# A change to a kernel

A Trainium2 kernel in raw Bass. Each change is traced through the code before it is run; then its result is given, and at the end why.

## The inputs

From the reference program:

~~~python
D_MODEL = 1024
BATCH = 1
SEQ = 512
DEPTH = 1
CHUNK = 64
Q_BLOCK = 128
PLE_DIM = 256
D_MIX = D_MODEL
D_ATTN = D_MIX // 2
D_CONV = D_MIX - D_ATTN
N_HEADS_A = 4
HEAD_DIM_V = D_ATTN // N_HEADS_A
HEAD_DIM_QK = HEAD_DIM_V // 2
CONV_WIDTH = 3
N_IN_PARTS = 8
D_IN = 4 * D_ATTN + 4 * D_CONV
EPS = 1e-6
SUBLN_EPS = 1e-5
DEPTH_2 = 2
N_MIXERS = 2
FOURIER_GROUPS = 4
FOURIER_GROUP_DIM = D_MODEL // FOURIER_GROUPS
RET_HEADS = 4
RET_QK_DIM = D_MODEL // RET_HEADS
RET_V_DIM = 2 * RET_QK_DIM
RET_CHUNK = 128
ROPE_BASE = 10000.0
D_FF = -(-8 * D_MODEL // (3 * 256)) * 256
_drawn_inputs = setup_inputs
def setup_inputs(seed=0):
    out = dict(first_inputs(seed))
    for name, value in second_inputs(seed + 1).items():
        if name != "x":
            out[name + "_2"] = value
    return out
def setup_inputs(seed=0):
    import zlib
    import numpy as np
    out = dict(_drawn_inputs(seed))
    spreads = {}
    factors = {'lambda_k1': 4.164,
     'lambda_q2': 4.39,
     'subln_gain': 6.354,
     'post_norm_gain': 4.275,
     'ple_norm_gain': 7.597,
     'b_ada_2': 5.312,
     'norm_mix_g_2': 44.333,
     'norm_ffn_g_2': 8.0,
     'final_norm_g_2': 8.049,
     'b_ada_final_2': 4.289}
    for name, (base, spread) in spreads.items():
        noise = np.random.default_rng([zlib.crc32(name.encode()), seed]).standard_normal(out[name].shape)
        drawn = base * np.exp(spread * noise) if base else spread * noise
        out[name] = __import__('jax').numpy.asarray(drawn.astype(out[name].dtype))
    for name, factor in factors.items():
        out[name] = (out[name] * factor).astype(out[name].dtype)
    return out
~~~

## The kernel

This version passes the check below. Parts that the changes do not touch are left out, as marked.

~~~python
import concourse.bass as bass
from concourse import mybir
from contextlib import ExitStack
P = 128
S = 512
D = 1024
KD = D // P
NH = 4
FF = 2816
FT = FF // P
NF = S // 2 + 2
HALF = (12, FT - 12)
TB = S // P
RING = 4
# ... lines 15 to 76 left out
AUX = {}
# ... lines 78 to 81 left out
    AUX[_name] = _c
# ... lines 83 to 96 left out
def build(nc, W, ADA, XT, PT, COLS, DIST, ROPE, DECAY, OUT):
# ... lines 98 to 100 left out
    with ctx:
        def sb(name, shape, dt=fp32):
            return ctx.enter_context(nc.sbuf_tensor(name, shape, dt))
        def sem(name):
            return ctx.enter_context(nc.semaphore(name))
# ... lines 106 to 108 left out
        ada_raw = sb("ada_raw", [P, ADA_RING, 1024])
        ada_acc = sb("ada_acc", [P, 1024])
        X = sb("X", [P, KD, S])
        a_hi = sb("a_hi", [P, KD, S], f32r)
        a_lo = sb("a_lo", [P, KD, S], f32r)
        b_hi = sb("b_hi", [P, 12, S], f32r)
        b_lo = sb("b_lo", [P, 12, S], f32r)
        sq = sb("sq", [P, 2, S])
        sqsum = sb("sqsum", [P, S])
# ... lines 118 to 124 stand in the diff
        rcol = sb("rcol", [P, TB])
        shift_hl = sb("shift_hl", [P, KD, 2], f32r)
        corr = sb("corr", [P, 2 * NH])
        scr = sb("scr", [P, 9216])
        banks = ctx.enter_context(nc.psum_tensor("banks", [P, 8, 512], fp32))
        aux = banks[:, 7, :]
# ... lines 131 to 168 left out
        raw_in = [sem(f"raw_in{s}") for s in range(RING)]
        whi = sem("whi")
        wlo = sem("wlo")
        w_used = sem("w_used")
        ada_in = [sem(f"ada_in{s}") for s in range(ADA_RING)]
        ada_sum = sem("ada_sum")
        x_in = [sem(f"x_in{m}") for m in range(KD)]
        first_in, first_hi, rest_in = sem("first_in"), sem("first_hi"), sem("rest_in")
        cols_in, p_in, dist_in, rope_in, dec_in = (
            sem(n) for n in ("cols_in", "p_in", "dist_in", "rope_in", "dec_in"))
        const = sem("const")
        link_s = sem("dve_link")
        tile_ready, raw_ready, z_ready = sem("tile_ready"), sem("raw_ready"), sem("z_ready")
        pre_sum = sem("pre_sum")
        bank_read = [sem(f"bank_read{b}") for b in range(7)]
        aux_ready, aux_free = sem("aux_ready"), sem("aux_free")
        sq_ready, sq_added, r_ready = sem("sq_ready"), sem("sq_added"), sem("r_ready")
        xg_s = sem("xg_s")
        h_ready, h_hi, a_ready = sem("h_ready"), sem("h_hi"), sem("a_ready")
        lam_in, lam_e = sem("lam_in"), sem("lam_e")
        za_t, sc_ready, sc_read, nm_ready, ex_ready, w_ready = (
            sem(n) for n in ("za_t", "sc_ready", "sc_read", "nm_ready", "ex_ready", "w_ready"))
        v_hi, wt_hi, pv_ready, o_copied, o_sq, o_r, o_out, mix_hi, mix_ready = (
# ... lines 192 to 197 stand in the diff
            sem(n) for n in ("gt_s", "xh", "xl", "shift_hi", "shift_ready"))
        z_hi, f_low, f_sum, f_hi, f_ready = (sem(n) for n in ("z_hi", "f_low", "f_sum", "f_hi", "f_ready"))
        half_ready, half_read, half_sq, half_sum, full_sum, half_stats, half_ln, half_r = (
            sem(n) for n in ("half_ready", "half_read", "half_sq", "half_sum", "full_sum", "half_stats", "half_ln",
                             "half_r"))
        half_h, half_hi, half_a, half_scaled, half_done, fin = (
            sem(n) for n in ("half_h", "half_hi", "half_a", "half_scaled", "half_done", "fin"))
        hid_t, hid_hi, hid_ready = (sem(n) for n in ("hid_t", "hid_hi", "hid_ready"))
        x_scaled, x_done = sem("x_scaled"), sem("x_done")
        rot, rot_hi, rot_ready, v_mean, vv_hi, v_ready, gg_t, pd, pd_hi, y_sq, y_qs, y_r, y_f, y_hi, y_ready = (
            sem(n) for n in ("rot", "rot_hi", "rot_ready", "v_mean", "vv_hi", "v_ready", "gg_t", "pd", "pd_hi",
                             "y_sq", "y_qs", "y_r", "y_f", "y_hi", "y_ready"))
        out_done = sem("out_done")
# ... lines 211 to 216 left out
        def key_row(s):
            return slice(7 * P, 8 * P) if s == 3 else slice(S * s, S * s + S - P * s)
        NORMS = dict(pre=0, post=1, ple=2, four=3, ffn0=4, rnorm=5, ffn1=6, final=7)
# ... lines 220 to 226 stand in the diff
        def front_of(v, m):
            n = SPLIT[v].index(m)
            return banks[:, front_bank[v][n // 2], n % 2 * HT:(n % 2 + 1) * HT]
# ... lines 230 to 239 left out
        def _(sp):
# ... lines 241 to 302 left out
        def _(pool):
# ... lines 304 to 325 left out
        def _(act):
            act.dma_start(cols[:, early_cols], COLS[:, early_cols]).then_inc(cols_in, 16)
            def split_w(at, c, first=False, free=False):
                if c >= N_CHUNK:
                    return
                act.wait_ge(raw_in[c % RING], at("slot", 16 * (c // RING + 1)))
                if not first and not free:
                    act.wait_ge(w_used, at("chunk", c - RING + 1))
                act.activation(w_hi[:, c % RING, :], w_raw[:, c % RING, :], ACT.Copy).then_inc(whi, 1)
# ... lines 335 to 397 left out
            for m in range(KD):
# ... lines 399 to 401 left out
                if m == 0:
# ... lines 403 to 405 left out
                    act.activation(w_hi[:, 0, HT * 2:], w_raw[:, 0, HT * 2:], ACT.Copy).then_inc(whi, 1)
# ... lines 407 to 415 left out
            act.wait_ge(aux_ready, AUX["pre"] + 1)
            act.activation(RPRE, aux, ACT.Ln, bias=eps6, scale=1.0 / D).then_inc(aux_free, 1)
            act.wait_ge(aux_free, AUX["pre"] + 1)
# ... lines 419 to 427 left out
            def weights_hi(at, b):
                n = (b + 1) * P
                act.wait_ge(aux_ready, at("aux", AUX["body"] + 1 + b + 1))
# ... lines 431 to 435 left out
            with act.Fori(0, NH) as i:
# ... lines 437 to 442 left out
                act.activation(tmp[:, 1, :], banks[:, 3, :], ACT.Tanh, scale=0.5).then_inc(za_t, 1)
                exps(at, 1)
                act.wait_ge(aux_ready, at("aux", AUX["body"] + 1))
                act.activation(b_hi[:, 8, :], aux, ACT.Copy).then_inc(v_hi, 1)
# ... lines 447 to 449 left out
                split_w(at, c0 + 9)
                weights_hi(at, 1)
                exps(at, 3)
                split_w(at, c0 + 10)
                weights_hi(at, 2)
                weights_hi(at, 3)
                act.wait_ge(z_ready, at("two", 2))
                act.activation(tmp[:, 1, :], banks[:, 3, :], ACT.Tanh, scale=0.5).then_inc(zc_t, 1)
# ... lines 458 to 463 stand in the diff
                split_w(at, c0 + 11)
                rsqrt(AUX["body"] + 5, P, eps5, o_r, at)
                act.wait_ge(o_out, at("one", 1))
                act.activation(b_hi[:, bass.ds(i, 1), :].rearrange("p a s -> p (a s)"), tmp[:, 0, :],
                               ACT.Copy).then_inc(mix_hi, 1)
            act.dma_start(PV, PT).then_inc(p_in, 16)
            act.wait_ge(p_in, 16)
            act.activation(b_hi[:, 8:10, :].rearrange("p k s -> p (k s)"), PV, ACT.Copy).then_inc(p_hi, 1)
            c0, t0 = CH["out"], TI["out"]
            for n in range(8):
                if n != 3:
                    split_w(flat, c0 + n + 4)
                if n >= 3:
                    for m in ((0, 1, 2, 3) if n == 3 else (n,)):
                        wait_tile(act, flat, t0 + m)
# ... lines 479 to 484 stand in the diff
                read_out(act.activation(E[:, m, :], banks[:, BANK[t], :], ACT.Copy), t)
            def x_high(m):
# ... lines 487 to 492 stand in the diff
            e_tile(3)
            for m in range(KD):
# ... lines 495 to 497 left out
                if m == 1:
                    split_w(flat, CH["ple"] + 4)
# ... lines 500 to 512 left out
            def gate_post(m):
                act.wait_ge(x_new, KD + m + 1)
                dst = banks[:, BANK[t0 + m], :] if m else sqsum[:, :]
                act.activation(dst, X[:, m, :], ACT.Square).then_inc(sq_ready, 1)
# ... lines 517 to 519 left out
                    ins.then_inc(xh, 1)
                else:
                    read_out(ins, t0)
# ... lines 523 to 528 stand in the diff
                if n == 3:
                    for m in range(4):
                        gate_tile(m)
                        if m == 0:
                            split_w(flat, c0 + n + 4)
# ... lines 534 to 541 left out
            act.wait_ge(aux_ready, AUX["four"] + 1)
            act.activation(rcol[:, :], aux[:, 0:TB], ACT.Ln, bias=eps6, scale=1.0 / D).then_inc(aux_free, 1)
            act.wait_ge(aux_free, AUX["four"] + 1)
            act.activation(rcol[:, :], rcol[:, :], ACT.Exp, scale=-0.5).then_inc(r_ready, 1)
            act.wait_ge(r_ready, NORMS["four"] + 1)
            c0, t1 = CH["dft1"], TI["dft1"]
            for z in range(2 * NH):
# ... lines 549 to 554 left out
                if z == 3:
                    act.wait_ge(aux_ready, AUX["fshift"] + 1)
                    split_w(flat, c0 + 4, free=True)
            c0, t0 = CH["dft2"], TI["dft2"]
            for g in range(NH):
# ... lines 560 to 569 left out
                for n in range(2):
                    act.wait_ge(f_sum, 2 * g + n + 1)
                    act.activation(b_hi[:, 2 * g + n, :], FM[:, 2 * (g % 2) + n, :], ACT.Copy).then_inc(f_hi, 1)
# ... lines 573 to 616 left out
            def keys_queries(at, c, t):
# ... lines 618 to 623 left out
                for n in range(4):
                    act.wait_ge(rot, at("four", n + 1))
                    act.activation(b_hi[:, n, :], RT[:, 1 + 2 * (n % 2), :], ACT.Copy).then_inc(rot_hi, 1)
            def head(at, c, t):
                for n in range(3):
                    split_w(at, c + n + 4)
                for n in range(5):
                    if n < 4:
                        wait_tile(act, at, t + n)
                        if n >= 2:
                            act.wait_ge(v_ready, at("four", n - 1))
                        read_out(act.activation(VR[:, n % 2, :], banks[:, BANK[t + n], :], ACT.Copy,
                                                accum_out=vsum[:, n:n + 1]), t + n)
                    if n:
                        act.wait_ge(v_mean, at("four", n))
# ... lines 639 to 646 left out
                for n in range(4):
                    act.wait_ge(pd, at("four", n + 1))
                    act.activation(b_hi[:, 8 + n, :], tmp[:, n % 2, :], ACT.Copy).then_inc(pd_hi, 1)
                split_w(at, c + 4)
                gate(1, t + 5)
                for n in range(4):
                    wait_read(act, at, t + 6 + n)
                    if n >= 3:
                        act.wait_ge(y_qs, at("three", n - 2))
# ... lines 656 to 669 stand in the diff
            RB = dict(chunk=16, slot=64, tile=28, bank=4, aux=1, four=4, three=3, one=1)
            act.dma_start(DEC, DECAY[0]).then_inc(dec_in, 16)
            keys_queries(flat, CH["ret"], TI["ret"])
            head(flat, CH["ret"] + 4, TI["ret"] + 4)
# ... lines 674 to 706 left out
            act.dma_start(OUT[:, KD - 1, BACK], X[:, KD - 1, BACK]).then_inc(out_done, 16)
        @block.vector
        def _(dve):
            linked = [0]
            def link(ins, at=flat):
                linked[0] += 1
                ins.then_inc(link_s, 1)
                dve.wait_ge(link_s, at("link", linked[0]))
            steps = [0]
            def ada(at=flat, k=1):
                for _ in range(k):
# ... lines 718 to 724 left out
                    else:
                        dve.wait_ge(ada_sum, at("ada", a))
                        ins = dve.scalar_tensor_tensor(out=ada_acc[:, :], in0=src, scalar=cact[:, f:f + 1],
                                                       in1=ada_acc[:, :], op0=ALU.mult, op1=ALU.add)
                    ins.then_inc(ada_sum, 1)
            def ada_out(u, g, at=flat, bank=None):
                dve.wait_ge(aux_ready, at("aux", u + 1))
# ... lines 732 to 736 left out
                if bank is None:
                    dve.tensor_tensor(dst, aux[:, 0:KD], b, ALU.add).then_inc(aux_free, 1)
                    return
                if bank == 6:
                    turned = banks[:, 6:8, :].rearrange("p a (f q) -> p (a f) q", q=P)
                    link(dve.tensor_reduce(ada_col, turned, AX.X, ALU.add), at)
                else:
                    for n, half in enumerate((bank, 7)):
                        turned = banks[:, half, :].rearrange("p (f q) -> p f q", q=P)
                        ins = dve.tensor_reduce(ada_col[:, 4 * n:4 * n + 4], turned, AX.X, ALU.add)
# ... lines 747 to 753 stand in the diff
                    dve.wait_ge(sq_added, added(v) + m - 1)
                dve.tensor_tensor(sqsum[:, :], sqsum[:, :], sq[:, m % 2, :], ALU.add).then_inc(sq_added, 1)
            def gained(name, m, g):
                dve.tensor_scalar(XG[name][:, m, :], X[:, m, :], g(m), None, ALU.mult).then_inc(xg_s, 1)
            def split_tile(v, t0, m, g, part, back):
# ... lines 759 to 765 left out
                ins = dve.scalar_tensor_tensor(out=X[:, m, part], in0=src,
# ... lines 767 to 772 left out
            def split_add(v, m, part, back):
                n = SPLIT_AT[v] + SPLIT[v].index(m) + 1
                if back:
                    dve.wait_ge(sq_ready, 8 * v + m + 1)
                    dve.wait_ge(sq_added, added(v) + m - 1)
                else:
                    dve.wait_ge(half_sq, n)
                    if m == SPLIT[v][0]:
                        dve.wait_ge(sq_added, added(v) + m - 1)
# ... lines 782 to 784 left out
                dve.tensor_tensor(sqsum[:, part], sqsum[:, part], sq[:, m % 2, part], ALU.add).then_inc(done, 1)
# ... lines 786 to 791 left out
            def split_norm(name, v, a, shift, t0, g, gained_by):
                low, full = [half_h, half_hi, half_a], [h_ready, h_hi, a_ready]
                def mult(m, part):
                    base = KH * (a - 1) if part is FRONT else 8 * a
                    up, _, done = low if part is FRONT else full
                    if m >= 2:
                        dve.wait_ge(done, base + m - 1)
                    dve.tensor_tensor(tmp[:, m % 2, part], XG[name][:, m, part], rinv[:, part], ALU.mult).then_inc(up, 1)
                def lo(m, part):
                    base = KH * (a - 1) if part is FRONT else 8 * a
                    _, hi, done = low if part is FRONT else full
                    dve.wait_ge(hi, base + m + 1)
                    dve.scalar_tensor_tensor(out=a_lo[:, m, part], in0=tmp[:, m % 2, part], scalar=shift(m),
                                             in1=a_hi[:, m, part].bitcast(fp32), op0=ALU.add,
                                             op1=ALU.subtract).then_inc(done, 1)
# ... lines 807 to 859 left out
                    if m >= 5 and not lag:
                        add_square(v, m)
# ... lines 862 to 868 stand in the diff
            dve.wait_ge(cols_in, 16)
            def raw_low(m):
                dve.wait_ge(h_hi, m + 1)
                dve.scalar_tensor_tensor(out=a_lo[:, m, :], in0=X[:, m, :], scalar=col("pre", m),
                                         in1=a_hi[:, m, :].bitcast(fp32), op0=ALU.mult,
                                         op1=ALU.subtract).then_inc(a_ready, 1)
# ... lines 875 to 883 left out
            dve.wait_ge(sq_ready, KD)
            dve.wait_ge(sq_added, 6)
            dve.tensor_tensor(sqsum[:, :], sqsum[:, :], sq[:, 1, :], ALU.add).then_inc(pre_sum, 1)
# ... lines 887 to 890 left out
            link(dve.tensor_scalar(gple, col("ple", 0, KD), 0.5, None, ALU.mult))
# ... lines 892 to 899 left out
            A0 = AUX["body"]
# ... lines 901 to 910 left out
            def softmax_b(at, b):
# ... lines 912 to 915 left out
                if b >= 2:
                    dve.wait_ge(aux_ready, at("aux", A0 + 1 + b - 2 + 1))
# ... lines 918 to 920 left out
            def weights_lo(at, b):
# ... lines 922 to 924 left out
                ins = dve.tensor_tensor(query_block(b_lo, b), src, query_block(b_hi, b).bitcast(fp32), ALU.subtract)
                if b == 3:
                    last = key_row(3)
                    ins = dve.tensor_tensor(key_rows(b_lo)[:, last], aux[:, 3 * P:S],
# ... lines 929 to 939 left out
            with dve.Fori(0, NH) as i:
# ... lines 941 to 950 left out
                dve.wait_ge(za_t, at("one", 1))
# ... lines 952 to 954 left out
                dve.wait_ge(v_hi, at("one", 1))
                dve.tensor_tensor(b_lo[:, 8, :], aux, b_hi[:, 8, :].bitcast(fp32), ALU.subtract).then_inc(aux_free, 1)
# ... lines 957 to 979 left out
                link(dve.tensor_tensor(tmp[:, 0, :], tmp[:, 0, :], VB, ALU.mult), at)
# ... lines 981 to 984 left out
                dve.wait_ge(zc_t, at("one", 1))
                read_out(dve.scalar_tensor_tensor(out=sq[:, 1, :], in0=tmp[:, 1, :], scalar=1.0, in1=banks[:, 3, :],
# ... lines 987 to 992 stand in the diff
                dve.scalar_tensor_tensor(out=b_lo[:, bass.ds(i + 4, 1), :].rearrange("p a s -> p (a s)"),
                                         in0=tmp[:, 0, :], scalar=0.5,
                                         in1=b_hi[:, bass.ds(i + 4, 1), :].rearrange("p a s -> p (a s)").bitcast(fp32),
                                         op0=ALU.mult, op1=ALU.subtract).then_inc(mix_ready, 1)
                ada(at, 2)
                dve.wait_ge(o_r, at("one", 1))
                dve.wait_ge(o_copied, at("one", 1))
# ... lines 1000 to 1004 left out
                dve.wait_ge(o_out, at("one", 1))
                dve.tensor_tensor(b_lo[:, bass.ds(i, 1), :].rearrange("p a s -> p (a s)"), tmp[:, 0, :],
                                  b_hi[:, bass.ds(i, 1), :].rearrange("p a s -> p (a s)").bitcast(fp32),
                                  ALU.subtract).then_inc(mix_ready, 1)
# ... lines 1009 to 1014 left out
            dve.tensor_tensor(b_lo[:, 8:10, :].rearrange("p k s -> p (k s)"), PV,
                              b_hi[:, 8:10, :].rearrange("p k s -> p (k s)").bitcast(fp32),
                              ALU.subtract).then_inc(p_ready, 1)
            t0 = TI["out"]
            for n in range(8):
                if n >= 3:
                    for m in ((0, 1, 2, 3) if n == 3 else (n,)):
                        dve.wait_ge(sq_ready, 8 + m + 1)
                        read_out(dve.tensor_copy(MIX[:, m, :], banks[:, BANK[t0 + m], :]), t0 + m)
# ... lines 1024 to 1029 stand in the diff
                                  ALU.subtract).then_inc(xg_ready, 1)
            dve.wait_ge(r_ready, 2)
            for m in range(KD):
                wait_read(dve, flat, t0 + m)
                link(dve.tensor_tensor(tmp[:, m % 2, :], MIX[:, m, :], rinv[:, :], ALU.mult))
                dve.scalar_tensor_tensor(out=X[:, m, :], in0=tmp[:, m % 2, :], scalar=col("post", m), in1=X[:, m, :],
                                         op0=ALU.mult, op1=ALU.add).then_inc(x_new, 1)
                if m:
                    xg_lo(m - 1)
                if m == 2:
                    ada_out(AUX["ada4"], 4)
# ... lines 1041 to 1046 stand in the diff
            scale_columns(1, col("mix", 0, KD), 1)
            for m in range(4, KD):
                wait_read(dve, flat, t1 + m)
# ... lines 1050 to 1053 left out
            dve.scalar_tensor_tensor(out=shift_hl[:, :, 1], in0=mod[:, 0:KD], scalar=float(S),
                                     in1=shift_hl[:, :, 0].bitcast(fp32), op0=ALU.mult,
                                     op1=ALU.subtract).then_inc(shift_ready, 1)
            def xg_low(m):
# ... lines 1058 to 1061 left out
                dve.scalar_tensor_tensor(out=XL[:, m, :], in0=X[:, m, :], scalar=gs[:, KD + m:KD + m + 1],
                                         in1=XH[:, m, :].bitcast(fp32), op0=ALU.mult,
                                         op1=ALU.subtract).then_inc(xl, 1)
            def add_gate_square(m):
                dve.wait_ge(sq_ready, 8 * 3 + m + 1)
# ... lines 1067 to 1082 left out
            dve.wait_ge(r_ready, NORMS["four"] + 1)
            for z in range(2 * NH):
                dve.wait_ge(z_hi, z + 1)
                for h in range(2):
                    half, tt = slice(2 * P * h, 2 * P * (h + 1)), 2 * (z % 2) + h
                    ins = dve.scalar_tensor_tensor(out=a_lo[:, z, half], in0=banks[:, BANK[td + z], half],
# ... lines 1089 to 1091 left out
            dve.wait_ge(aux_ready, AUX["fshift"] + 1)
# ... lines 1093 to 1095 left out
            dve.tensor_reduce(corr[0:1, NH:2 * NH], parts[0:1, :, 2:4], AX.X, ALU.add).then_inc(aux_free, 1)
            dve.wait_ge(aux_free, AUX["fshift"] + 1)
# ... lines 1098 to 1211 left out
            def rotate(at, t):
# ... lines 1213 to 1216 left out
                for n in range(2):
# ... lines 1218 to 1226 left out
                    dve.tensor_tensor(RT[:, 1, :], RT[:, 0, :], RT[:, 1, :], ALU.subtract).then_inc(rot, 1)
# ... lines 1228 to 1230 left out
                    if n:
                        dve.wait_ge(rot_ready, at("four", 2))
# ... lines 1233 to 1236 left out
            def gate(at, n, tt):
                dve.wait_ge(gg_t, at("four", n + 1))
                read_out(dve.scalar_tensor_tensor(out=GG[:, n, :], in0=RT[:, n, :], scalar=1.0,
                                                  in1=banks[:, BANK[tt], :], op0=ALU.add, op1=ALU.mult), tt)
            def head(at, t):
                for n in range(5):
# ... lines 1243 to 1246 left out
                    if n:
                        dve.wait_ge(vv_hi, at("four", n))
                        dve.scalar_tensor_tensor(out=b_lo[:, 3 + n, :], in0=VR[:, (n - 1) % 2, :],
                                                 scalar=vmean[:, n - 1:n], in1=b_hi[:, 3 + n, :].bitcast(fp32),
                                                 op0=ALU.add, op1=ALU.subtract).then_inc(v_ready, 1)
# ... lines 1252 to 1254 left out
                def score_lo(n):
                    dve.wait_ge(pd_hi, at("four", n + 1))
                    read_out(dve.tensor_tensor(b_lo[:, 8 + n, :], tmp[:, n % 2, :], b_hi[:, 8 + n, :].bitcast(fp32),
                                               ALU.subtract), t + 1 + n)
                for n in range(4):
# ... lines 1260 to 1264 left out
                    if n:
                        dve.wait_ge(pd, at("four", n))
                        score_lo(n - 1)
                dve.wait_ge(pd, at("four", 4))
                score_lo(3)
                gate(at, 1, t + 5)
                def add_sq(n):
                    dve.wait_ge(y_sq, at("four", n + 1))
                    if n >= 2:
                        dve.wait_ge(y_qs, at("three", n - 1))
                    dve.tensor_tensor(sqsum[:, :], sqsum[:, :], sq[:, n % 2, :], ALU.add).then_inc(y_qs, 1)
                for n in range(4):
                    wait_tile(dve, at, t + 6 + n)
                    read_out(dve.tensor_copy(Y[:, n, :], banks[:, BANK[t + 6 + n], :]), t + 6 + n)
# ... lines 1279 to 1284 stand in the diff
                    link(dve.tensor_tensor(GG[:, n, :], GG[:, n, :], Y[:, n, :], ALU.mult), at)
                def normed(n):
                    dve.tensor_tensor(Y[:, n, :], GG[:, n, :], rinv[:, :], ALU.mult).then_inc(y_f, 1)
                def y_low(n):
                    dve.wait_ge(y_hi, at("four", n + 1))
                    dve.scalar_tensor_tensor(out=b_lo[:, 8 + n, :], in0=Y[:, n, :], scalar=0.5,
                                             in1=b_hi[:, 8 + n, :].bitcast(fp32), op0=ALU.mult,
                                             op1=ALU.subtract).then_inc(y_ready, 1)
                product(0, t)
                product(1, t + 5)
                dve.wait_ge(y_r, at("one", 1))
# ... lines 1296 to 1304 stand in the diff
                normed(3)
                y_low(3)
            PER = dict(tile=28, bank=4, aux=1, four=4, three=3, one=1, sixteen=16)
            first, t0 = TI["ret"], TI["retbody"]
# ... lines 1309 to 1344 left out
        def _(pe):
            pos = [0, 0]
            def chunk_begins(at, width, fine=False):
                c, q = pos
                slot = c % RING
# ... lines 1350 to 1379 left out
            def split_tiles(v, t0, ks, rhs, ready, mid):
                kept = {}
                pe.wait_ge(aux_free, AUX[("ffn0", "rnorm", "ffn1", "final")[v - 4]])
# ... lines 1383 to 1394 left out
                for m in SPLIT[v]:
                    out = banks[:, BANK[t0 + m], BACK]
                    wait_bank(flat, t0 + m)
                    for n, k in enumerate(ks):
                        signals = w_used if kept[m, k][0] and kept_before(kept, m, k) else None
                        mm = part_mul(out, kept[m, k], rhs(k), BACK, n == 0, n == len(ks) - 1, signals)
# ... lines 1401 to 1407 stand in the diff
                return list(kept)[0] != (m, k)
# ... lines 1409 to 1415 stand in the diff
                    his, los = (half_hi, half_a) if part is FRONT else (h_hi, a_ready)
                    base = KH * (a - 1) if part is FRONT else KD * a
                    for k in range(KH):
                        x = rhs(k)
                        x_hi, x_lo = x
                        for m in range(4):
                            if part is FRONT:
# ... lines 1423 to 1445 left out
            def gemm(at, t0, M, ks, rhs, ready=None, first_outer=True, hook=None, norm=None, begun=0, split=None,
# ... lines 1447 to 1494 left out
            def rhs_b(k):
                return b_hi[:, k, :], b_lo[:, k, :]
# ... lines 1497 to 1515 stand in the diff
                for f in range(KD):
                    mm = pe.matmul(aux[:, f:f + 1], ada_acc[:, f * P:(f + 1) * P], ones[:, 0:1], start=True, stop=True)
                mm.then_inc(aux_ready, 1)
            def ada_turn(at, u, g, bank):
                pe.wait_ge(ada_sum, at("ada", KD * (g + 1)))
                pe.wait_ge(aux_free, at("aux", u))
                for f in range(KD):
                    out = banks[:, bank if f < KD // 2 else 7, f % 4 * P:(f % 4 + 1) * P]
                    mm = pe.transpose(out, ada_acc[:, f * P:(f + 1) * P], ident)
# ... lines 1525 to 1531 stand in the diff
                if b == 0:
                    wait_read(pe, at, t0)
# ... lines 1534 to 1540 left out
            def transpose_v(at):
                wait_read(pe, at, t0 + 2)
                pe.wait_ge(aux_free, at("aux", A0))
                for s in range(TB):
                    mm = pe.transpose(aux[:, s * P:(s + 1) * P], VB[:, s * P:(s + 1) * P], ident)
                mm.then_inc(aux_ready, 1)
            def transpose_w(at, b):
                pe.wait_ge(w_ready, at("unit", b + 1))
                pe.wait_ge(aux_free, at("aux", A0 + 1 + b))
                for s in range(b + 1):
                    mm = pe.transpose(aux[:, s * P:(s + 1) * P], WT[:, b % 2, s * P:(s + 1) * P], ident)
                mm.then_inc(aux_ready, 1)
            def values(at):
                pe.wait_ge(aux_free, at("aux", A0 + 2 + TB - 1))
# ... lines 1555 to 1574 left out
                transpose_w(at, 2)
                body_head(at, 7, lambda n: transpose_w(at, 3) if n == 6 else None)
            def body_tail(at, n):
# ... lines 1578 to 1585 stand in the diff
            def first_hook(n):
                if n == 19:
                    pe.wait_ge(pre_sum, 1)
                    stats(flat, AUX["pre"])
            gemm(flat, t0, 4, range(KD), rhs_a, lambda k: pe.wait_ge(a_ready, k + 1), hook=first_hook, norm=0,
# ... lines 1591 to 1611 left out
            def out_hook(n):
                body_tail(last, n)
                if n == 31:
                    pe.wait_ge(aux_free, AUX["body"] + 7 * NH)
            gemm(flat, TI["out"], KD, ATT_KS, rhs_b, mix_wait, hook=out_hook)
            pe.wait_ge(p_ready, 1)
            def gemm_e(t0):
                for m in range(KD):
# ... lines 1620 to 1635 stand in the diff
            def rinv_columns():
                wait_read(pe, flat, TI["gate"] + KD - 1)
                pe.wait_ge(aux_free, AUX["four"])
                for tt in range(TB):
                    mm = pe.matmul(aux[:, tt:tt + 1], sqsum[:, tt * P:(tt + 1) * P], ones[:, 0:1], start=True, stop=True)
                mm.then_inc(aux_ready, 1)
            def shift_columns():
                pe.wait_ge(shift_ready, 1)
                pe.wait_ge(aux_free, AUX["fshift"])
# ... lines 1645 to 1675 left out
            shift_columns().then_inc(aux_ready, 1)
# ... lines 1677 to 1717 left out
            def swiglu(layer, a_in, with_ada, v, name):
                for part, n_hid in zip("ab", HALF):
# ... lines 1720 to 1725 left out
                    if first:
                        split_start(t, a_in, v - 1, rhs_a)
                        gemm(flat, t, 4, range(KD), rhs_a, lambda k: pe.wait_ge(a_ready, KD * a_in + k + 1),
# ... lines 1729 to 1757 left out
                    gemm(flat, base_t, KD, range(n_hid), rhs_b, lambda k: pe.wait_ge(hid_ready, j + k + 1),
                         hook=tenth if first and with_ada else None, split=None if first else v, mid=5)
            swiglu(0, 1, True, 5, "rnorm")
            def token_major(at, t0):
                for k in range(KD):
                    for tt in range(TB):
# ... lines 1764 to 1771 left out
                            mm.then_inc(w_used, 1)
                        pe.matmul(out, a_lo[:, k, c], wh, start=False, stop=False)
                        mm = pe.matmul(out, a_hi[:, k, c], wh, start=False, stop=(k == KD - 1))
# ... lines 1775 to 1782 stand in the diff
                gemm(at, t, 1, range(KD), rhs_a, None, False)
                ts = t + 1
                for s in range(TB):
                    wait_bank(at, ts + s)
                    if s == 0:
                        pe.wait_ge(rot_ready, at("four", 4))
# ... lines 1789 to 1796 left out
                pe.wait_ge(v_ready, at("four", 4))
                for n in range(4):
                    wait_bank(at, t + 6 + n)
                    out = banks[:, BANK[t + 6 + n], :]
                    for s in range(TB):
                        if n == 0:
                            wait_read(pe, at, ts + s)
                        c = slice(n * P, (n + 1) * P)
                        pe.matmul(out, b_lo[:, 4 + s, c], b_hi[:, 8 + s, :], start=(s == 0), stop=False)
# ... lines 1806 to 1812 stand in the diff
            head(flat, TI["ret"] + 4)
            PER = dict(chunk=16, tile=28, bank=4, aux=1, four=4, three=3, one=1)
            t0 = TI["retbody"]
            with pe.Fori(0, NH - 1) as i:
                at, prev = Head(i, **PER), At(i, **PER)
                gemm(at, t0, 4, range(KD), rhs_a)
                gemm(at, t0 + 4, KD, range(4), lambda k: rhs_b(8 + k),
                     lambda k: pe.wait_ge(y_ready, prev("four", k + 1)))
# ... lines 1821 to 1826 left out
def weight_stream(w_in, w_out, w_ple_proj, w_ple_gate, w_fourier_out, w_ret_in, w_ret_out, w_ffn_in, w_ffn_out, dfts):
# ... lines 1828 to 1832 left out
    def gemm(w, K, M, ks=None, first_outer=True, k0=0, cols=None):
        for k, m in gemm_order(K, M, ks, first_outer):
            tile(w, k0 + k, cols[m] if cols else m * P)
# ... lines 1836 to 1845 left out
    def swiglu(layer):
        k0 = 0
        for n_hid in HALF:
            for b in range(n_hid // 2):
                f = k0 + 2 * b
                cols = [f * P, FF + f * P, (f + 1) * P, FF + (f + 1) * P]
# ... lines 1852 to 1891 left out
def kernel(**inputs):
# ... lines 1893 to 1910 left out
    cols = np.concatenate([
# ... lines 1912 to 1914 left out
        np.broadcast_to(lam, (P, 256)), np.broadcast_to(slopes, (P, NH)), np.eye(P, dtype=np.float32),
# ... lines 1916 to 1926 left out
~~~

## The check

Each version is built for the chip and then run in the instruction-level simulator with its race detector on. The run must end, and the outputs must be finite and agree with the reference within bounds. A version can fail by a data race, a semaphore race, a deadlock, NaN or inf, wrong values, a read of memory that it has not written, or a refusal by the build. The simulator fills memory that was never written with NaN and refuses most reads of bytes that still belong to an earlier tile.

## Change 1, to the kernel above

~~~diff
--- before.py
+++ after.py
@@ -118,7 +118,8 @@
         rinv = sb("rinv", [P, S])
         tmp = sb("tmp", [P, 2, S])
         cols = sb("cols", [P, NCOL])
-        ones = sb("ones", [P, P])
+        ones_r = sb("ones_r", [P, P], f32r)
+        ones = ones_r[:, :].bitcast(fp32)
         small = sb("small", [P, 72])
         mod = sb("mod", [P, N_ADA * KD])
         gs = sb("gs", [P, 5 * KD])
@@ -192,6 +193,8 @@
             sem(n) for n in ("v_hi", "wt_hi", "pv_ready", "o_copied", "o_sq", "o_r", "o_out", "mix_hi",
                              "mix_ready"))
         zc_t, cv_out = sem("zc_t"), sem("cv_out")
+        o_sum, o_rest, y_sum, y_rest = (sem(n) for n in ("o_sum", "o_rest", "y_sum", "y_rest"))
+        sum_hi, sum_lo = sem("sum_hi"), sem("sum_lo")
         p_hi, p_ready = sem("p_hi"), sem("p_ready")
         x_new, xg_hi, xg_ready, e_ready = (sem(n) for n in ("x_new", "xg_hi", "xg_ready", "e_ready"))
         gt_s, xh, xl, shift_hi, shift_ready = (
@@ -220,7 +223,7 @@
         def col(name, n=0, k=1):
             return cols[:, COL[name] + n:COL[name] + n + k]
         def added(v):
-            return 6 * (v - (v > 3))
+            return (0, 6, 13, 20, 20, 26, 32, 38)[v]
         FRONT, BACK = slice(0, HT), slice(HT, S)
         front_bank = {4: (BANK[TI["fout"] + 1],), 5: (6,), 6: (BANK[TI["retout"] + 1], BANK[TI["retout"] + 2]),
                       7: (6,)}
@@ -458,6 +461,8 @@
                 act.wait_ge(pv_ready, at("one", 1))
                 act.activation(sq[:, 0, :], banks[:, 4, :], ACT.Copy).then_inc(o_copied, 1)
                 act.activation(sqsum[:, :], banks[:, 4, :], ACT.Square).then_inc(o_sq, 1)
+                act.wait_ge(o_sq, at("one", 1))
+                act.activation(b_hi[:, 8, :], sqsum[:, :], ACT.Copy).then_inc(o_sum, 1)
                 act.wait_ge(cv_out, at("one", 1))
                 act.activation(b_hi[:, bass.ds(i + 4, 1), :].rearrange("p a s -> p (a s)"), tmp[:, 0, :], ACT.Copy,
                                scale=0.5).then_inc(mix_hi, 1)
@@ -479,6 +484,9 @@
                         square(flat, 1, m, banks[:, BANK[t0 + m], :])
                         if n == 3 and m == 0:
                             split_w(flat, c0 + n + 4)
+            def sum_high(n, v):
+                act.wait_ge(sq_added, added(v) + 7)
+                act.activation(b_hi[:, 10, :], sqsum[:, :], ACT.Copy).then_inc(sum_hi, 1)
             def e_tile(m):
                 t = TI["ple"] + m
                 wait_tile(act, flat, t)
@@ -487,6 +495,7 @@
                 act.wait_ge(x_new, m + 1)
                 act.activation(a_hi[:, m, :], X[:, m, :], ACT.Copy).then_inc(xg_hi, 1)
             e_tile(0)
+            sum_high(0, 1)
             e_tile(1)
             rsqrt(AUX["post"], D, eps6, r_ready)
             e_tile(2)
@@ -523,6 +532,8 @@
             for n in range(8):
                 if n not in (3, 7):
                     split_w(flat, c0 + n + 4)
+                if n == 0:
+                    sum_high(1, 2)
                 if n == 1:
                     act.activation(shift_hl[:, :, 0], mod[:, 0:KD], ACT.Copy, scale=float(S)).then_inc(shift_hi, 1)
                     rsqrt(AUX["ple"], D, eps6, r_ready)
@@ -656,14 +667,17 @@
                     act.activation(sqsum[:, :] if n == 0 else sq[:, n % 2, :], Y[:, n, :],
                                    ACT.Square).then_inc(y_sq, 1)
                 split_w(at, c + 5)
+                act.wait_ge(y_qs, at("three", 3))
+                act.activation(b_hi[:, 4, :], sqsum[:, :], ACT.Copy).then_inc(y_sum, 1)
                 rsqrt(AUX["ret"], 4 * P, eps6, y_r, at)
                 gate(2, t + 10)
-                split_w(at, c + 6)
                 def y_high(n):
                     act.wait_ge(y_f, at("four", n + 1))
                     act.activation(b_hi[:, 8 + n, :], Y[:, n, :], ACT.Copy, scale=0.5).then_inc(y_hi, 1)
-                for n in range(3):
-                    y_high(n)
+                y_high(0)
+                y_high(1)
+                split_w(at, c + 6)
+                y_high(2)
                 gate(3, t + 11)
                 y_high(3)
                 split_w(at, c + 7)
@@ -747,7 +761,7 @@
                     link(ins, at)
                 dve.tensor_tensor(dst, ada_col, b, ALU.add).then_inc(aux_free, 1)
             def add_square(v, m):
-                if m in (-1, 0, KD - 1):
+                if m in (-1, 0) or (v, m) == (0, KD - 1):
                     return
                 dve.wait_ge(sq_ready, 8 * v + m + 1)
                 if m >= 2:
@@ -862,7 +876,8 @@
             dve.memset(zero, 0.0)
             dve.memset(eps6, 1e-6)
             dve.memset(eps5, 1e-5)
-            dve.memset(ones[:, :], 1.0).then_inc(const, 1)
+            link(dve.memset(tmp[:, 0, 0:P], 1.0))
+            dve.tensor_scalar(ones_r[:, :], tmp[:, 0, 0:P], 1.0, None, ALU.mult).then_inc(const, 1)
             for v, row0, rest in ((but0, 0.0, 1.0), (minus_but0, 0.0, -1.0), (flip, 1.0, -1.0)):
                 link(dve.memset(v, rest))
                 link(dve.memset(v[0:1, :], row0))
@@ -987,6 +1002,8 @@
                                                   op0=ALU.add, op1=ALU.mult), t0 + 7)
                 wait_read(dve, at, t0 + 7)
                 dve.tensor_tensor(tmp[:, 0, :], tmp[:, 0, :], sq[:, 1, :], ALU.mult).then_inc(cv_out, 1)
+                dve.wait_ge(o_sum, at("one", 1))
+                dve.tensor_tensor(b_lo[:, 8, :], sqsum[:, :], b_hi[:, 8, :].bitcast(fp32), ALU.subtract).then_inc(o_rest, 1)
                 ada(at, 1)
                 dve.wait_ge(mix_hi, at("two", 1))
                 dve.wait_ge(cv_out, at("one", 1))
@@ -1024,6 +1041,11 @@
                         add_square(1, m)
                 ada(k=(1, 1, 1, 1, 1, 2, 1, 0)[n])
             t1 = TI["ple"]
+            def sum_low(n):
+                dve.wait_ge(sum_hi, n + 1)
+                dve.tensor_tensor(b_lo[:, 10, :], sqsum[:, :], b_hi[:, 10, :].bitcast(fp32),
+                                  ALU.subtract).then_inc(sum_lo, 1)
+            sum_low(0)
             def xg_lo(m):
                 dve.wait_ge(xg_hi, m + 1)
                 dve.tensor_tensor(a_lo[:, m, :], X[:, m, :], a_hi[:, m, :].bitcast(fp32),
@@ -1041,6 +1063,7 @@
             xg_lo(KD - 1)
             for m in range(KD):
                 add_square(2, m)
+            sum_low(1)
             t0 = TI["gate"]
             dve.wait_ge(r_ready, 3)
             dve.wait_ge(aux_free, AUX["body"] + 7 * NH)
@@ -1279,6 +1302,8 @@
                     if n >= 2:
                         add_sq(n - 1)
                 add_sq(3)
+                dve.wait_ge(y_sum, at("one", 1))
+                dve.tensor_tensor(b_lo[:, 4, :], sqsum[:, :], b_hi[:, 4, :].bitcast(fp32), ALU.subtract).then_inc(y_rest, 1)
                 def product(n, tt):
                     wait_read(dve, at, tt)
                     wait_read(dve, at, t + 6 + n)
@@ -1296,9 +1321,10 @@
                 normed(0)
                 normed(1)
                 gate(at, 2, t + 10)
+                y_low(0)
                 product(2, t + 10)
                 normed(2)
-                for n in range(3):
+                for n in range(1, 3):
                     y_low(n)
                 gate(at, 3, t + 11)
                 product(3, t + 11)
@@ -1401,7 +1427,7 @@
                         count += 1
                         if count == mid:
                             pe.wait_ge(half_sum, SPLIT_AT[v] + len(SPLIT[v]))
-                            pe.matmul(aux[:, FRONT], ones[:, :], sqsum[:, FRONT], start=True,
+                            pe.matmul(aux[:, FRONT], ones, sqsum[:, FRONT], start=True,
                                       stop=True).then_inc(half_stats, 1)
                     mm.then_inc(tile_ready, 1)
             def kept_before(kept, m, k):
@@ -1409,7 +1435,7 @@
             def back_stats(v):
                 pe.wait_ge(full_sum, v - 3)
                 pe.wait_ge(half_ln, v - 3)
-                pe.matmul(aux[:, BACK], ones[:, :], sqsum[:, BACK], start=True, stop=True).then_inc(aux_ready, 1)
+                pe.matmul(aux[:, BACK], ones, sqsum[:, BACK], start=True, stop=True).then_inc(aux_ready, 1)
             def split_start(t0, a, v, rhs):
                 tiles = {}
                 for part in (FRONT, BACK):
@@ -1497,19 +1523,14 @@
             def stats(at, u):
                 if u > 0:
                     pe.wait_ge(aux_free, at("aux", u))
-                pe.matmul(aux, ones[:, :], sqsum[:, :], start=True, stop=True).then_inc(aux_ready, 1)
-            def keep_warm(n=1):
-                for _ in range(n):
-                    pe.matmul(banks[:, 6, :], ones[:, :], cols[:, 0:S], start=True, stop=True)
-            def norm_stats(v, name):
-                pe.wait_ge(sq_added, added(v) + 6)
-                if AUX[name] > 0:
-                    pe.wait_ge(aux_free, AUX[name])
-                pe.matmul(aux, ones[:, :], sqsum[:, :], start=True, stop=False)
-                pe.wait_ge(sq_ready, 8 * v + 8)
-                pe.matmul(aux, ones[:, :], sq[:, 1, :], start=False, stop=True).then_inc(aux_ready, 1)
-                if name not in ("post", "ple", "final"):
-                    keep_warm(2 if name == "four" else 1)
+                pe.matmul(aux, ones, sqsum[:, :], start=True, stop=True).then_inc(aux_ready, 1)
+            def sum_of(slot):
+                pe.matmul(aux, ones_r[:, :], b_lo[:, slot, :], start=True, stop=False)
+                pe.matmul(aux, ones_r[:, :], b_hi[:, slot, :], start=False, stop=True).then_inc(aux_ready, 1)
+            def norm_stats(n, name):
+                pe.wait_ge(sum_lo, n + 1)
+                pe.wait_ge(aux_free, AUX[name])
+                sum_of(10)
             def ada_columns(at, u, g):
                 pe.wait_ge(ada_sum, at("ada", KD * (g + 1)))
                 pe.wait_ge(aux_free, at("aux", u))
@@ -1525,7 +1546,7 @@
                 mm.then_inc(aux_ready, 1)
             pe.wait_ge(const, 1)
             for _ in range(WARM):
-                pe.matmul(banks[:, 6, 0:P], ones[:, :], ones[:, :], start=True, stop=True)
+                pe.matmul(banks[:, 6, 0:P], ones, ones, start=True, stop=True)
             A0, t0 = AUX["body"], TI["body"]
             def scores(at, b):
                 n = (b + 1) * P
@@ -1578,8 +1599,9 @@
                 if n == 2:
                     values(at)
                 if n == 9:
-                    pe.wait_ge(o_sq, at("one", 1))
-                    stats(at, A0 + 5)
+                    pe.wait_ge(o_rest, at("one", 1))
+                    pe.wait_ge(aux_free, at("aux", A0 + 5))
+                    sum_of(8)
                 if n == 14:
                     ada_turn(at, A0 + 6, 0, 4)
             per = dict(chunk=8, tile=8, bank=2, aux=7, unit=4, one=1, two=2, eight=8, ada=8)
@@ -1620,16 +1642,16 @@
                     wait_bank(flat, t0 + m)
                     for k in range(2):
                         mul(flat, BANK[t0 + m], b_hi[:, 8 + k, :], b_lo[:, 8 + k, :], k == 0, k == 1, k == 1)
-                    if m == 1:
-                        norm_stats(1, "post")
+                    if m == 2:
+                        norm_stats(0, "post")
                     if m == 3:
                         ada_columns(flat, AUX["ada4"], 4)
             gemm_e(TI["ple"])
             def gate_wait(k):
                 pe.wait_ge(xg_ready, k + 1)
             def gate_hook(n):
-                if n == 27:
-                    norm_stats(2, "ple")
+                if n == 30:
+                    norm_stats(1, "ple")
             gemm(flat, TI["gate"], KD, range(KD), rhs_a, gate_wait, True, gate_hook)
             t0, c0 = TI["dft1"], CH["dft1"]
             slot = c0 % RING
@@ -1775,8 +1797,9 @@
                         if k == KD - 1:
                             mm.then_inc(tile_ready, 1)
             def group_stats(at):
-                pe.wait_ge(y_qs, at("three", 3))
-                stats(at, AUX["ret"])
+                pe.wait_ge(y_rest, at("one", 1))
+                pe.wait_ge(aux_free, at("aux", AUX["ret"]))
+                sum_of(4)
             def head(at, t):
                 token_major(at, t)
                 t += 4
@@ -1806,7 +1829,7 @@
                         pe.matmul(out, b_hi[:, 4 + s, c], b_lo[:, 8 + s, :], start=False, stop=False)
                         mm = pe.matmul(out, b_hi[:, 4 + s, c], b_hi[:, 8 + s, :], start=False, stop=(s == 3))
                     mm.then_inc(tile_ready, 1)
-                gemm(at, t + 10, 1, range(KD), rhs_a, None, False, lambda n: group_stats(at) if n == 4 else None)
+                gemm(at, t + 10, 1, range(KD), rhs_a, None, False, lambda n: group_stats(at) if n == 6 else None)
                 gemm(at, t + 11, 1, range(KD), rhs_a, None, False)
             split_start(TI["ret"], 2, 5, rhs_a)
             gemm(flat, TI["ret"], 4, range(KD), rhs_a, lambda k: pe.wait_ge(a_ready, 2 * KD + k + 1), begun=KH)
~~~

### Trace

1. The diff, in order.
   - `ones` becomes a bitcast of the new f32r tile `ones_r`, of the same size.
   - Six semaphores are new: `o_sum`, `o_rest`, `y_sum`, `y_rest`, `sum_hi`, `sum_lo`.
   - `added(v)` becomes a table.
   - ACT in the body copies `sqsum` to `b_hi[:, 8]`. `sum_high` writes `b_hi[:, 10]` twice.
   - The ret head writes `b_hi[:, 4]`, and `split_w(c + 6)` moves after two `y_high` calls.
   - DVE: `add_square` now takes tile 7, `ones_r` is filled through `tmp`, three kinds of residual go to `b_lo` slots 8, 10 and 4, and `y_low(0)` moves up.
   - PE: `sum_of` uses two f32r matmuls into `aux`, `keep_warm` goes, and hook positions move (m 1 to 2, n 27 to 30, n 4 to 6).

2. Who writes `ones_r` before its first read? `link(dve.memset(tmp[:, 0, 0:P], 1.0))` waits for its own completion. Then `tensor_scalar` writes f32r with `.then_inc(const, 1)`, and PE has `pe.wait_ge(const, 1)` before the warm matmuls. The value 1.0 is exact in the rounded format. The extra link is counted by `linked[0]`, outside any loop, so later waits shift with it. The views `ones[:, 0:1]` and `ones` remain fp32 beside fp32 operands, while `sum_of` pairs f32r with f32r. SBUF bytes do not grow: 512 per partition before and after.

3. Does the `added` table agree with the increments?
   - v=0: tiles 1..6 add, 6 in all, since `(v, m) == (0, KD - 1)` returns. The existing `wait_ge(sq_added, 6)` matches.
   - v=1: tiles 1..7 give 7, reaching 13.
   - v=2: 7 more, reaching 20.
   - v=3: old `added(3)` and `added(4)` were both 18, so the gate squares do not use this semaphore. The new pair is 20, 20.
   - v=4..7: steps of 6, as before.

   Would a v of 4 or more now call `add_square(v, 7)`? The old step of 6 fits `split_add`, where the last back tile goes to `full_sum`. `back_stats` waits `full_sum`, so tile 7 goes the split way. The constants of SPLIT are left out, and nothing printed contradicts this.

4. Waits for tile 7 at v=1: `sq_ready` 16, then `sq_added` >= 6+6=12, then the increment to 13. `sum_high(0, 1)` waits 6+7=13. At v=2 the first trip m=1 waits `sq_ready` 18. The last, m=7, waits `sq_ready` 24 and `sq_added` 19 and gives 20, which `sum_high(1, 2)` waits for. The counts match exactly.

5. Body, slot 8: could ACT overwrite V while `values` still reads it? The copy sits behind `act.wait_ge(pv_ready, at("one", 1))`, and `pv_ready` marks the value matmuls. The read of `sqsum` follows `act.wait_ge(o_sq, at("one", 1))`, which covers the same-engine read-after-write. DVE writes `b_lo[:, 8]` only after `o_sum`, hence also after `pv_ready`. PE reads both after `o_rest`. `o_sum` comes after the high copy, so both halves are ordered.

6. The next writer of slot 8: in the next trip ACT waits for `aux_ready` at body+1, a later count on the in-order PE than that of `sum_of(8)`. In the last trip, the PV copy into slots 8:10 follows `rsqrt(AUX["body"] + 5, ...)`, which needs the aux result. `sqsum` is rewritten by ACT only after that rsqrt, whose input needed DVE's residual. This closes.

7. Is there a cycle at tail n=9? PE waits `o_rest`. DVE reaches it after `cv_out`, which needs `zc_t` and tile t0+7 of the same trip, both available before the tail. ACT gives `o_sum` before waiting for `cv_out`, and DVE gives `cv_out` before waiting for `o_sum`. With `chunk=8`, n=9 is in chunk c0+9, split before. The final ada steps come after `o_rest`, and `ada_turn` comes at n=14. No cycle.

8. Slot 10 at "post": key rows used the upper slots, and their last PE readers precede `pv_ready`. `gemm_e` reads slots 8 and 9 only. ACT runs `e_tile(0)`, the copy, `e_tile(1)`, then the rsqrt. PE computes m=0, 1, 2, then waits `sum_lo` 1. DVE's `sum_low(0)` comes after all MIX copies. `e_tile(2)` is after the rsqrt, but PE needs only the old out-tile banks for m=2, already read by ACT and DVE. The `AUX["ada4"]` step at m=3 keeps its order.

9. "ple": `sum_high(1, 2)` at n=0 follows `split_w(c0 + 4)`, which needs chunk c0 used. PE uses it at gate n=0..7, before blocking at n=30. Chunk c0+3 holds n=24..31 and is split before. ACT's next split, c0+5, needs c0+1, used by n=15. DVE delivers `xg_lo(KD - 1)` before `sum_low(1)`, so `gate_wait` up to k=7 is met. Reusing slot 10 is safe since ACT passed the "post" rsqrt, which required both matmuls. The next `sqsum` write waits on `x_new` KD+1, behind `r_ready` 3.

10. `norm_stats` loses its `sq_added` and `sq_ready` waits. `sum_lo` covers them: it follows the high copy, which waits for all seven adds. `keep_warm` only wrote bank 6 with discarded data.

11. Ret, slot 4: does PE still read V there? `y_qs` 3 comes from `add_sq(3)`, needing `y_sq` 4 and so tile t+9, the last value matmul (`wait_tile` on t+6+n). Matmuls finish in program order, as the Trainium skill's TensorE page says, so V slots 4..7 are free. DVE's low write waits for `y_sum`. The next head's V writes come after this head's rsqrt, which consumed `sum_of(4)`. Increments of `y_qs` are three per head, matching `three=3`.

12. PE at t+10, n=6 waits `y_rest`. ACT before `y_sum` has only `split_w(c + 5)`, already ahead of the rsqrt when stats stood in the same tile, so nothing new is demanded of that tile. Then ACT: tanh gate 2, `y_high(0)`, `y_high(1)`, split, `y_high(2)`. DVE: normed 0 and 1 (`y_f` 2), gate 2, `y_low(0)` needing `y_hi` 1, product 2, normed 2 (`y_f` 3), then lows 1 and 2. Each wait has its supplier ahead. The moved split's `w_used` comes from matmuls independent of the y lows, since gate tiles t+10 and t+11 read `rhs_a`.

13. Numerics: high plus low of a positive sum against ones, accumulated `start=True` then `stop=True`, gives nearly the fp32 sum. Every summand is included once: tile 0 directly, tiles 1..7 by adds, where tile 7 formerly came from a second matmul. No double count.

14. Weighing: no fault followed from the printed lines. The riskiest new access is ACT's write of `b_hi[:, 4]` over V in the ret head, closed by `act.wait_ge(y_qs, at("three", 3))`. The remaining risk is hidden callers of `add_square` and hidden aliases of slot 10. The forecast is a pass.

Verdict before the run: it passes the check (chance of passing: 87 in 100).

### Result

The version passed the check. It also gave the right result on a Trainium2 chip.

## Why change 1 passed

A near version failed with a data race:

~~~text
RaceCondition: Single-core race (core 0)
READ(sqsum) without proper synchronization with prior op WRITE(sqsum) which is DVE instruction #28, but this READ is only synchronized with DVE instructions through #26.
Prior Instruction I-2204 : DVE TensorTensor wait:S[sq_added]>=6 out=[dt.float32@sqsum_set:[[512, 128], [1, 512]]] in=[dt.float32@sqsum_set:[[512, 128], [1, 512]], dt.float32@sq_set+512:[[1024, 128], [1, 512]]] op=AluOpType.add  update:S[sq_added]++1
[cut]
~~~

From that version to this one:

~~~diff
--- before.py
+++ after.py
@@ -762,5 +762,5 @@
                 dve.tensor_tensor(dst, ada_col, b, ALU.add).then_inc(aux_free, 1)
             def add_square(v, m):
-                if m in (-1, 0):
+                if m in (-1, 0) or (v, m) == (0, KD - 1):
                     return
                 dve.wait_ge(sq_ready, 8 * v + m + 1)
~~~

The easiest place to break is the shared `add_square`. The change lets tile 7 be added for norms 1 and 2, since `sum_high` needs the whole sum in `sqsum`. The pre norm still adds tile 7 separately: `dve.wait_ge(sq_added, 6)`, then a `tensor_tensor` of `sq[:, 1, :]` into `sqsum` that raises `pre_sum`. `or (v, m) == (0, KD - 1)` leaves norm 0 with tiles 1 to 6, so six increments match that wait and `added(1) == 6`.

The near version lacks that clause. Its named write waits `S[sq_added]>=6`, reads `sq_set+512`, which is `sq[:, 1, :]`, and adds into `sqsum`: this is `add_square(0, 7)`. The reader is cut from the message. It is likely the separate add, whose wait for 6 does not cover the seventh increment. By the code, tile 7 would also be counted twice and the later bases would be one short; not run.

The deciding rule is in the message: a read needs synchronization with the earlier write. The Trainium skill's VectorE page adds that this holds on one engine too, because the DRAIN does not make a same-engine read-after-write safe. For norms 1 and 2, `sum_high` waits for 13 and 20, the counts after seven adds each. The residual waits for `sum_hi` and the matmuls for `sum_lo`.

The trace in hindsight. The forecast was right. Step 3 decided it: it quoted the returning clause, counted six adds for v=0 and matched them with the existing wait for 6. Step 4's 12, 13, 18, 19, 20 and 24 recount correctly. Steps 3, 5 and 8 lean on left-out lines: the SPLIT constants, where `pv_ready` is raised, and who last read slot 10. Step 14 left open hidden callers of `add_square` and aliases of slot 10; the pass found no such fault in the simulator, and the chip run gave the right result. Step 14 ranked the ret head's slot 4 as riskiest, while the near version broke at the norm 0 exclusion that step 3 had already closed.

To carry over. When a shared helper starts adding one more tile, list each caller that already adds that tile by itself, and compare its literal semaphore wait and the next base count with the new number of increments.
